# A change to a kernel

A Trainium2 kernel in raw Bass. Each change is traced through the code before it is run; then its result is given, and at the end why.

## The inputs

From the reference program:

~~~python
D_MODEL = 1024
BATCH = 1
SEQ = 512
DEPTH = 2
DEC_BATCH = 8
DEC_SEQ = 8
PAST_LEN = 4096
PAGE_SIZE = 128
N_EVEN = (DEPTH + 1) // 2
N_ODD = DEPTH // 2
CONV_A_DIM = D_MODEL // 2
CONV_A_W = 3
DN_HEADS = 4
DN_HEAD_DIM = (D_MODEL // 2) // DN_HEADS
DN_DIM = DN_HEADS * DN_HEAD_DIM
DN_CONV_W = 4
DN_CHUNK = 64
EVEN_IN = 3 * CONV_A_DIM + 4 * DN_DIM + 2 * DN_HEADS
RET_HEADS = 8
RET_QK_DIM = D_MODEL // RET_HEADS
RET_V_DIM = 2 * D_MODEL // RET_HEADS
RET_CHUNK = 64
ODD_IN = 2 * D_MODEL + 4 * D_MODEL
ROPE_BASE = 10000.0
D_FF = ((-(-8 * D_MODEL // 3) + 255) // 256) * 256
EPS = 1e-6
GN_EPS = 1e-5
kernel_name = "hybrid_conv_deltanet_retention_step"
F32 = jnp.float32
_drawn_inputs = setup_inputs
def setup_inputs(seed: int = 0) -> dict:
    key = jax.random.key(seed)
    ks = jax.random.split(key, 32)
    nrm = lambda k, shape, s: jax.random.normal(k, shape, F32) * s
    dt = jnp.exp(jax.random.uniform(ks[10], (N_EVEN, DN_HEADS), F32, np.log(1e-3), np.log(1e-1)))
    return {
        "x_prompt": nrm(ks[0], (BATCH, SEQ, D_MODEL), 1.0),
        "x_sample": nrm(ks[1], (DEC_BATCH, DEC_SEQ, D_MODEL), 1.0),
        "state_conv_a": nrm(ks[2], (N_EVEN, DEC_BATCH, CONV_A_W - 1, CONV_A_DIM), 1.0),
        "state_conv_qkv": nrm(ks[3], (N_EVEN, DEC_BATCH, DN_CONV_W - 1, 3 * DN_DIM), 1.0),
        "state_delta": nrm(ks[4], (N_EVEN, DEC_BATCH, DN_HEADS, DN_HEAD_DIM, DN_HEAD_DIM), 0.1),
        "state_ret": nrm(ks[5], (N_ODD, DEC_BATCH, RET_HEADS, RET_QK_DIM, RET_V_DIM), 1.0),
        "norm_mix": 1.0 + nrm(ks[6], (DEPTH, D_MODEL), 0.02),
        "norm_ffn": 1.0 + nrm(ks[7], (DEPTH, D_MODEL), 0.02),
        "final_norm": 1.0 + nrm(ks[8], (D_MODEL,), 0.02),
        "even_w_in": nrm(ks[9], (N_EVEN, D_MODEL, EVEN_IN), D_MODEL ** -0.5),
        "even_conv_a": nrm(ks[11], (N_EVEN, CONV_A_W, CONV_A_DIM), CONV_A_W ** -0.5),
        "even_conv_qkv": nrm(ks[12], (N_EVEN, DN_CONV_W, 3 * DN_DIM), DN_CONV_W ** -0.5),
        "even_a_log": jnp.log(jax.random.uniform(ks[13], (N_EVEN, DN_HEADS), F32, 1.0, 16.0)),
        "even_dt_bias": dt + jnp.log(-jnp.expm1(-dt)),
        "even_dn_norm": 1.0 + nrm(ks[14], (N_EVEN, DN_HEAD_DIM), 0.02),
        "even_w_out": nrm(ks[15], (N_EVEN, D_MODEL, D_MODEL), D_MODEL ** -0.5),
        "odd_w_in": nrm(ks[16], (N_ODD, D_MODEL, ODD_IN), D_MODEL ** -0.5),
        "odd_gn_g": 1.0 + nrm(ks[17], (N_ODD, 2 * D_MODEL), 0.02),
        "odd_gn_b": nrm(ks[18], (N_ODD, 2 * D_MODEL), 0.02),
        "odd_w_out": nrm(ks[19], (N_ODD, 2 * D_MODEL, D_MODEL), (2 * D_MODEL) ** -0.5),
        "ffn_w_gate": nrm(ks[20], (DEPTH, D_MODEL, D_FF), D_MODEL ** -0.5),
        "ffn_w_up": nrm(ks[21], (DEPTH, D_MODEL, D_FF), D_MODEL ** -0.5),
        "ffn_w_down": nrm(ks[22], (DEPTH, D_FF, D_MODEL), D_FF ** -0.5),
    }
def setup_inputs(seed=0):
    import zlib
    import numpy as np
    out = dict(_drawn_inputs(seed))
    spreads = {}
    factors = {'norm_ffn': 3.006,
     'final_norm': 2.991,
     'even_dn_norm': 6.645,
     'odd_gn_g': 6.752,
     'odd_gn_b': 6.799}
    for name, (base, spread) in spreads.items():
        noise = np.random.default_rng([zlib.crc32(name.encode()), seed]).standard_normal(out[name].shape)
        drawn = base * np.exp(spread * noise) if base else spread * noise
        out[name] = __import__('jax').numpy.asarray(drawn.astype(out[name].dtype))
    for name, factor in factors.items():
        out[name] = (out[name] * factor).astype(out[name].dtype)
    return out
~~~

## The kernel

This version passes the check below. Parts that the changes do not touch are left out, as marked.

~~~python
from contextlib import ExitStack
import numpy as np
import concourse.bass as bass
from concourse import mybir
F32 = mybir.dt.float32
F32R = mybir.dt.float32r
ALU = mybir.AluOpType
ACT = mybir.ActivationFunctionType
ds = bass.ds
P = 128
D = 1024
KT = D // P
TP = 512
NB, LS = 8, 8
TS = NB * LS
T = TP + TS
HALF = T // 2
NC = TP // P
CA = D // 2
DN_H, DN_D = 4, 128
RET_H, RET_V = 8, 256
EVEN_IN = 3 * CA + 4 * DN_H * DN_D + 2 * DN_H
ODD_IN = 6 * D
FF = 2816
FT = FF // P
PAST = 4096
WA, WQ = 3, 4
EPS, GN_EPS = 1e-6, 1e-5
ROPE_BASE = 10000.0
PADA = WA - 1 + TP + NB * (LS + WA - 1)
PADQ = WQ - 1 + TP + NB * (LS + WQ - 1)
NA, NQ = PADA - (WA - 1), PADQ - (WQ - 1)
SA, SQ = WA - 1 + TP, WQ - 1 + TP
PHASES = {
# ... lines 35 to 48 left out
PLAIN = {"even": 7, "even_end": 5, "odd": 6, "odd_end": 4}
DOWN = (8, 8, FT - 16)
FIRST = (2, 0, 1)
RAW_LAG, SPLIT_LAG = 3, 2
class Plan:
    def __init__(self):
        self.unit0, self.mark0, self.raw0, self.pair0 = {}, {}, {}, {}
        units, marks, raws, pairs = 0, 0, [0] * 4, [0] * 2
        seen_raw, seen_split, self.ends = [], [], []
        for name, (count, raw, split, pair) in PHASES.items():
            self.unit0[name], self.mark0[name] = units, marks
            self.raw0[name], self.pair0[name] = list(raws), list(pairs)
            for i in range(count):
                self.ends += [marks + i * self.marks(name) + self.unit_mark(name, j) + 1 for j in range(len(raw))]
            units += count * len(raw)
            marks += count * self.marks(name)
            raws = [n + count * raw.count(s) for s, n in enumerate(raws)]
            pairs = [n + count * pair.count(s) for s, n in enumerate(pairs)]
            seen_raw += list(raw) * count
            seen_split += list(split) * count
        assert tuple(seen_split[:len(FIRST)]) == FIRST
        for seen, lag in ((seen_raw, RAW_LAG), (seen_split, SPLIT_LAG)):
            assert all(len(set(seen[n:n + lag])) == len(seen[n:n + lag]) for n in range(len(seen)))
    def marks(self, phase):
        _, raw, _, pair = PHASES[phase]
        return len(raw) if phase[:4] == "down" else len(pair)
    def unit_mark(self, phase, j):
        plain = PLAIN.get(phase, 99)
        return j if j < plain else plain + 4 * (j - plain) + 3
    def sum_mark(self, phase, n):
        return 3 * n + 2 if phase[:4] == "down" else n
    def split_free(self, phase, i, j, again=False):
        k = j - SPLIT_LAG
        if k >= 0:
            return self.mark0[phase] + i * self.marks(phase) + self.unit_mark(phase, k) + 1
        if self.unit0[phase] + j < len(FIRST):
            return 1
        back = self.mark0[phase] - self.ends[self.unit0[phase] + k]
        if PHASES[phase][0] > 1:
            inside = self.marks(phase) - 1 - self.unit_mark(phase, k + len(PHASES[phase][1]))
            back = inside if again else min(back, inside)
        return self.mark0[phase] + i * self.marks(phase) - back
    def unit(self, phase, i, j):
        return self.unit0[phase] + i * len(PHASES[phase][1]) + j
    def landed(self, phase, i, j):
        raw = PHASES[phase][1]
        s = raw[j]
        return s, (i * raw.count(s) + self.raw0[phase][s] + raw[:j + 1].count(s)) * 16
    def split_slot(self, phase, j):
        return PHASES[phase][2][j]
    def summed(self, phase, i, n):
        return self.mark0[phase] + i * self.marks(phase) + self.sum_mark(phase, n) + 1
    def pair(self, phase, n):
        return PHASES[phase][3][n]
    def drained(self, phase, i, n):
        pair = PHASES[phase][3]
        return i * pair.count(pair[n]) + self.pair0[phase][pair[n]] + pair[:n].count(pair[n])
class Steps:
    def __init__(self, sem, names):
        self.sem, self.names, self.at = sem, names, 0
    def done(self, ins, name):
        assert self.names[self.at % len(self.names)] == name, (name, self.names[self.at % len(self.names)])
        self.at += 1
        ins.then_inc(self.sem, 1)
    def wait(self, eng, i, name):
        eng.wait_ge(self.sem, i * len(self.names) + self.names.index(name) + 1)
MASKS = (1, 2, 4, 8, 16, 32, 64)
def constants():
    j, i = np.arange(P)[:, None], np.arange(P)[None, :]
    same = (j // LS == i // LS)[:TS, :TS]
    def padded(a):
        return np.pad(a, ((0, P - a.shape[0]), (0, 0)))
# ... lines 121 to 126 left out
    pos = np.concatenate([np.arange(TP), np.tile(PAST + np.arange(LS), NB)]).astype(np.float32)
    inv = (ROPE_BASE ** (-np.arange(P // 2) / (P // 2))).astype(np.float32)
    ang = (inv[:, None] * pos[None, :]).astype(np.float32).astype(np.float64)
    odd = np.concatenate([np.tile(np.cos(ang), (2, 1)), np.concatenate([-np.sin(ang), np.sin(ang)])], axis=1)
    heads = []
    for h in range(RET_H):
# ... lines 133 to 135 left out
        inner = np.tile(gamma ** (np.arange(P) + 1.0), (P, 1))
        inner_s = np.tile(gamma ** (np.arange(TS) % LS + 1.0), (P, 1))
        kdec = gamma ** (P - 1.0 - np.arange(P))[:, None]
        kdec_s = gamma ** (LS - 1.0 - np.arange(P) % LS)[:, None]
        cdec = np.tile([[gamma ** float(P), gamma ** float(LS)]], (P, 1))
# ... lines 141 to 143 left out
COL_NORM = (0, 16, 8, 24, 32)
COL_GN_G, COL_GN_B = 40, 56
ROWS_1 = 72
COL_CONV_A, COL_CONV_Q, COL_DN = ROWS_1, ROWS_1 + WA * 4, ROWS_1 + WA * 4 + WQ * 12
ROWS_2 = WA * 4 + WQ * 12 + 1
_LATER = tuple(s for s in MASKS if s > 1)
A_PE = ("ab_t", "gcum")
A_ACT = ("abs", "exp", "nega", "ln", "beta", "kdec")
A_DVE = ("zero", "gate", "sum", "ad", "relu", "softplus", "neg", "g", "gc0", "gc")
E_PE = ("rows", "l2k", "kk", "l2q", "tk", "kq", "tv", "P1", *(f"{a}{s}" for s in _LATER for a in "PQ"),
        "u0", "Rs", "S0", "o0", "R1", "u1", "S1", "o1", "R2", "u2", "us", "S2", "o2", "R3", "u3", "S3", "o3",
        "os", "onorm", "Ss")
E_ACT = ("gr", "eg", "ks", "k_sq", "dt_lo", "dm_lo", "k_ln", "k_inv", "dm", "dt", "qs", "q_sq", "vs", "q_ln", "q_inv",
         *(f"p{s}" for s in _LATER), "yah", "uu0", "uu1", "uu2", "us_", "uu3", "o_sq", "o_ln", "o_inv", "ybh")
E_DVE = ("pw", "gate", "pre_k", "ck0", "ck1", "ck2", "ck", "pre_v", "bg", "pre_q",
# ... lines 159 to 162 left out
E_POOL = ("df", "dtm", "b1", "b2", "kbg", "km", "b4", "b8", "qg", "b16", "b32", "b64", "um")
O_PE = ("att", "tk", "tv0", "tv1", "kv", "op", "os", "mean", "var", "kvs")
O_ACT = ("kdt", "v0", "v1", "osq", "oln", "oinv", "yh0", "yh1")
O_DVE = ("tk", "rk", "tq", "rq", "qg", "att", "r0", "r1", "r2", "r3", "of_p", "of_s", "o_both", "cen", "sq_both",
         "on0", "y0", "on1", "y1", "yl0", "yl1", "rs")
O_POOL = ("kdm",)
def build(nc, x_prompt, x_sample, state_conv_a, state_conv_qkv, state_delta, state_ret, norm_mix, norm_ffn,
# ... lines 170 to 173 left out
    plan = Plan()
    ctx = ExitStack()
    with ctx:
        def sb(stack, name, shape, dt=F32):
            return stack.enter_context(nc.sbuf_tensor(name, [P] + shape, dt))
        def sem(name):
            return ctx.enter_context(nc.semaphore(name))
# ... lines 181 to 195 left out
        acc = ctx.enter_context(nc.psum_tensor("acc", [P, 2, 2, 512], F32))
        mx = ctx.enter_context(nc.psum_tensor("mx", [P, 4, 512], F32))
# ... lines 198 to 246 left out
            ch = sb(m, "ch", [3 * P + 4])
# ... lines 248 to 270 left out
        s_co, s_ch = sem("odd_consts_in"), sem("head_decays_in")
# ... lines 272 to 274 left out
        multiplied = sem("multiplied")
        drained = [sem("drained_0"), sem("drained_1")]
        s_setup_t, s_setup_c = sem("setup_transposed"), sem("setup_copied")
        s_eps = sem("constants_set")
        q_sq, q_ss, q_sum, q_std, q_rs, q_xf, q_hi = (sem("norm_" + n) for n in (
            "squared", "added", "summed", "log", "inverse", "scaled", "hi"))
        q_lo = [sem("norm_lo_even"), sem("norm_lo_odd")]
        f_hi, f_lo = sem("ffn_hi"), sem("ffn_lo")
        state_in, state_free = sem("state_in"), sem("state_sent")
        ret_in, ret_free, o_start = sem("ret_in"), sem("ret_sent"), sem("odd_head_begun")
        rows_turned, rows_copied, rows_sent = sem("rows_turned"), sem("rows_copied"), sem("rows_sent")
        y_norm, y_row, y_sent = sem("y_normed"), sem("y_row_ready"), [sem("y_sent_0"), sem("y_sent_1")]
        e_pe, e_act, e_dve, e_pool = (Steps(sem("even_" + n), N) for n, N in (
            ("tensor", E_PE), ("scalar", E_ACT), ("vector", E_DVE), ("gpsimd", E_POOL)))
        a_pe, a_act, a_dve = (Steps(sem("gates_" + n), N) for n, N in (
            ("tensor", A_PE), ("scalar", A_ACT), ("vector", A_DVE)))
        o_pe, o_act, o_dve, o_pool = (Steps(sem("odd_" + n), N) for n, N in (
            ("tensor", O_PE), ("scalar", O_ACT), ("vector", O_DVE), ("gpsimd", O_POOL)))
        block_ = ctx.enter_context(nc.Block())
        def pair_view(p):
            return acc[:, p, :, 0:HALF]
        def halves(a):
            return a.rearrange("p (a n) -> p a n", a=2)
        def chunks(a):
            return a.rearrange("p (c n) -> p c n", n=P)
        def sample_pad(buf, pre, pad):
            return buf[:, pre + TP:pad].rearrange("p (b n) -> p b n", b=NB)
        def seqs(a):
            return a.rearrange("p (b n) -> p b n", b=NB)
        def emptied(eng, phase, i, n):
            eng.wait_ge(drained[plan.pair(phase, n)], plan.drained(phase, i, n) + 1)
        def outputs_at(buf, at, stride):
            return buf[:, at:at + NB * stride].rearrange("p (b n) -> p b n", b=NB)[:, :, 0:LS]
        def diagonal(buf):
            return buf[:, :].rearrange("p (b n) -> p b n", b=NB)[:, :, 0:LS]
        def each_chunk(a):
            return a.unsqueeze(1).to_broadcast([P, NC, P])
        def state_in_wait(eng, i):
            eng.wait_ge(state_in, 16 * (i + 1))
        def wcol(w, col, n=P):
            return w.rearrange("(k p) c -> p k c", p=P)[:, :, ds(col, n)]
        w_e, w_o, w_eo, w_oo = even_w_in[0], odd_w_in[0], even_w_out[0], odd_w_out[0]
        E_K, E_Q, E_UNITS = 4 * CA, 3 * CA, (5 * CA, 6 * CA, CA, 2 * CA, 0)
        O_K, O_Q, O_UNITS = D, 0, (2 * D, 2 * D + P, 4 * D, 4 * D + P)
        def load(sp, phase, i, j, dst, src, slots=1):
            s, _ = plan.landed(phase, i, j)
            if slots:
                sp.wait_ge(w_ready, plan.unit(phase, i, j) + slots)
            sp.dma_start(dst(raw[:, s, :]), src).then_inc(raw_in[s], 16)
        def by_kt(n=KT):
            return lambda r: r[:, 0:n * P].rearrange("p (k c) -> p k c", k=n)
        def two_rows(r):
            return r.rearrange("p (k c) -> p k c", k=2)
        def split_hi(act, phase, i, j, n=KT, again=False):
            s, there = plan.landed(phase, i, j)
            d = plan.split_slot(phase, j)
            act.wait_ge(raw_in[s], there)
            act.wait_ge(multiplied, plan.split_free(phase, i, j, again))
            nc.scalar.activation(w_hi[:, d, 0:n * P], raw[:, s, 0:n * P], ACT.Copy).then_inc(hi_ready, 1)
        def split_lo(pool, phase, i, j, n=KT, again=False):
            s, d = plan.landed(phase, i, j)[0], plan.split_slot(phase, j)
            pool.wait_ge(hi_ready, plan.unit(phase, i, j) + 1)
            nc.gpsimd.tensor_tensor(w_lo[:, d, 0:n * P], raw[:, s, 0:n * P], w_hi[:, d, 0:n * P].bitcast(F32),
                                    ALU.subtract).then_inc(w_ready, 1)
        def product(pe, out, whi, wlo, mhi, mlo, first, last):
            for n, (w, mv) in enumerate(((whi, mhi), (whi, mlo), (wlo, mhi))):
                for h in range(2):
                    ins = nc.tensor.matmul(out[:, h, :], w, mv[:, h * HALF:(h + 1) * HALF],
                                           start=first and n == 0, stop=last and n == 2)
            return ins
        def unit(pe, phase, i, j, a=0, b=KT, wait_norm=None):
            d, p = plan.split_slot(phase, j), plan.pair(phase, j)
            if a == 0:
                pe.wait_ge(w_ready, plan.unit(phase, i, j) + 1 + RAW_LAG)
                pe.wait_ge(drained[p], plan.drained(phase, i, j))
            for k in range(a, b):
                hi, lo = w_hi[:, d, k * P:(k + 1) * P], w_lo[:, d, k * P:(k + 1) * P]
                if wait_norm is None:
                    ins = product(pe, pair_view(p), hi, lo, xn_hi[:, k, :], xn_lo[:, k, :], k == 0, k == KT - 1)
                    continue
                pe.wait_ge(q_hi, wait_norm * KT + k + 1)
                for n, (w, mv) in enumerate(((hi, xn_hi), (lo, xn_hi), (hi, xn_lo))):
                    if mv is xn_lo:
                        pe.wait_ge(q_lo[k % 2], (wait_norm * KT + k) // 2 + 1)
                    for half in range(2):
                        ins = nc.tensor.matmul(pair_view(p)[:, half, :], w, mv[:, k, half * HALF:(half + 1) * HALF],
                                               start=k == 0 and n == 0, stop=k == KT - 1 and n == 2)
            if b == KT:
                ins.then_inc(multiplied, 1)
        def two_units(pe, norm, one, other):
            for k in range(KT):
                for phase, j in (one, other):
                    unit(pe, phase, 0, j, k, k + 1, wait_norm=norm)
        def rows_unit(pe, phase, i, j, base, src_hi, src_lo):
            d = plan.split_slot(phase, j)
            pe.wait_ge(w_ready, plan.unit(phase, i, j) + 1 + RAW_LAG)
            for mb in range(4):
                p = plan.pair(phase, base + mb)
                pe.wait_ge(drained[p], plan.drained(phase, i, base + mb))
                for k in range(2):
                    c = (4 * k + mb) * P
                    ins = product(pe, pair_view(p), w_hi[:, d, c:c + P], w_lo[:, d, c:c + P],
                                  src_hi[:, k, :], src_lo[:, k, :], k == 0, k == 1)
                ins.then_inc(multiplied, 1)
        NORM_AFTER = (lambda m: ("x", 0, m), lambda m: ("even_end", 0, PLAIN["even_end"] + m),
                      lambda m: ("down0", m // 2, m % 2), lambda m: ("odd_end", 0, PLAIN["odd_end"] + m),
                      lambda m: ("down1", m // 2, m % 2))
        POOLED = (0, 5, 7, 5, 7)
        def norm_sum(pe, k):
            first = POOLED[k]
            if first:
                pe.wait_ge(q_ss, k * (KT - 1) + first)
                for h in range(2):
                    nc.tensor.matmul(mx[:, h, 0:HALF], ones, n_ss[:, h * HALF:(h + 1) * HALF], start=True, stop=False)
            for t in range(first, KT):
                pe.wait_ge(q_sq, k * KT + t + 1)
                for h in range(2):
                    ins = nc.tensor.matmul(mx[:, h, 0:HALF], ones, n_sq[:, t % 2, h * HALF:(h + 1) * HALF],
                                           start=t == 0, stop=t == KT - 1)
                ins.then_inc(q_sum if t == KT - 1 else q_ss, 1)
        LN_EXP, SILU = "natural_log_exp_and_others", "silu_and_others"
        def load_table(name):
            nc.scalar.preload_act_table_set(name)
        def square(act, k, t):
            emptied(act, *NORM_AFTER[k](t))
            if t >= 2:
                act.wait_ge(q_ss, k * (KT - 1) + t - 1)
            nc.scalar.activation(n_sq[:, t % 2, :], x[:, t, :], ACT.Square).then_inc(q_sq, 1)
        def norm_scalar(act, k, last=False):
            load_table(LN_EXP)
            act.wait_ge(q_sum, k + 1)
            nc.scalar.activation(halves(n_rs[:, :]), mx[:, 0:2, 0:HALF], ACT.Ln, bias=eps[:, 0:1],
                                 scale=1.0 / D).then_inc(q_std, 1)
            act.wait_ge(q_std, k + 1)
            nc.scalar.activation(n_rs[:, :], n_rs[:, :], ACT.Exp, scale=-0.5).then_inc(q_rs, 1)
            if not last:
                for t in range(KT):
                    act.wait_ge(q_xf, k * KT + t + 1)
                    nc.scalar.activation(xn_hi[:, t, :], n_xf[:, t % 4, :], ACT.Copy).then_inc(q_hi, 1)
        def add_square(pool, k, t):
            pool.wait_ge(q_sq, k * KT + t + 1)
            if t == 0:
                nc.gpsimd.tensor_copy(n_ss[:, :], n_sq[:, 0, :]).then_inc(q_ss, 1)
            else:
                pool.wait_ge(q_ss, k * (KT - 1) + t)
                nc.gpsimd.tensor_tensor(n_ss[:, :], n_ss[:, :], n_sq[:, t % 2, :], ALU.add).then_inc(q_ss, 1)
        def low_part(eng, k, t):
            eng.wait_ge(q_hi, k * KT + t + 1)
            engine = nc.gpsimd if t % 2 else nc.vector
            engine.tensor_tensor(xn_lo[:, t, :], n_xf[:, t % 4, :], xn_hi[:, t, :].bitcast(F32),
                                 ALU.subtract).then_inc(q_lo[t % 2], 1)
        def norm_gpsimd(pool, k):
            for t in range(1, KT, 2):
                low_part(pool, k, t)
        def norm_vector(dve, k, last=False):
            dve.wait_ge(q_rs, k + 1)
            for t in range(KT):
# ... lines 432 to 435 left out
                nc.vector.scalar_tensor_tensor(out=dst, in0=x[:, t, :], scalar=g, in1=n_rs[:, :], op0=ALU.mult,
                                               op1=ALU.mult).then_inc(y_norm if last else q_xf, 1)
                if not last and t % 2 == 1:
                    low_part(dve, k, t - 1)
# ... lines 440 to 443 left out
        def add_to_x(dve, phase, i, n, m):
            p = plan.pair(phase, n)
            dve.wait_ge(multiplied, plan.summed(phase, i, n))
            dst = x[:, m, :] if isinstance(m, int) else x[:, m, :].rearrange("p a n -> p (a n)")
            nc.vector.tensor_tensor(halves(dst), pair_view(p), halves(dst), ALU.add).then_inc(drained[p], 1)
        def ffn_tensor(pe, layer):
            up, down, k = f"up{layer}", f"down{layer}", 2 * layer + 1
            with pe.Fori(0, FT // 2) as i:
                for t in range(2):
                    unit(pe, up, i, 2 * t, wait_norm=k if t == 0 else None)
                    unit(pe, up, i, 2 * t + 1)
            pe.wait_ge(f_lo, (layer + 1) * FT - 1)
            with pe.Fori(0, KT // 2) as i:
                for t in range(2):
                    p = plan.pair(down, t)
                    pe.wait_ge(drained[p], plan.drained(down, i, t))
                    for j in range(3):
                        d = plan.split_slot(down, 3 * t + j)
                        pe.wait_ge(w_ready, plan.unit(down, i, 3 * t + j) + 1 + RAW_LAG)
                        for q in range(DOWN[j]):
# ... lines 464 to 466 left out
                            ins = product(pe, pair_view(p), w_hi[:, d, q * P:(q + 1) * P],
                                          w_lo[:, d, q * P:(q + 1) * P], h_hi[:, k2, :], h_lo[:, k2, :],
                                          k2 == 0, k2 == FT - 1)
                        ins.then_inc(multiplied, 1)
        def down_size(j):
            return DOWN[j % 3]
        def ahead(split, eng, phase, i, j, n=lambda j: KT):
            m = len(PHASES[phase][1])
            if j < m:
                split(eng, phase, i, j, n(j))
            else:
                split(eng, phase, i + 1, j - m, n(j - m), again=True)
        EVEN_END = (0, 1, 2, 3, ("up0", 0, 0), 4, 5, 6, ("up0", 0, 1), 7)
        ODD_END = (0, 1, 2, 3, ("up1", 0, 0), 4, 5, 6, ("up1", 0, 1), 7)
        def squares_while_splitting(eng, split, step, k, sequence):
            for what in sequence:
                if isinstance(what, int):
                    if what < POOLED[k] or step is square:
                        step(eng, k, what)
                else:
                    split(eng, *what)
        def ffn_scalar(act, layer):
            up, down = f"up{layer}", f"down{layer}"
            load_table(SILU)
            with act.Fori(0, FT // 2) as i:
                for t in range(2):
                    act.wait_ge(multiplied, plan.summed(up, i, 2 * t))
                    act.wait_ge(drained[1], plan.drained(up, i, 2 * t + 1))
                    nc.scalar.activation(halves(f_g[:, :]), pair_view(0), ACT.Silu).then_inc(drained[0], 1)
                    ahead(split_hi, act, up, i, 2 * t + 2)
                    ahead(split_hi, act, up, i, 2 * t + 3)
                    act.wait_ge(drained[1], plan.drained(up, i, 2 * t + 1) + 1)
                    nc.scalar.activation(h_hi[:, ds(i * 2 + t, 1), :].rearrange("p a n -> p (a n)"), f_h[:, :],
                                         ACT.Copy).then_inc(f_hi, 1)
            with act.Fori(0, KT // 2 - 1) as i:
                for j in range(6):
                    ahead(split_hi, act, down, i, j + 2, down_size)
        def ffn_gpsimd(pool, layer):
            up, down = f"up{layer}", f"down{layer}"
            with pool.Fori(0, FT // 2) as i:
                for j in range(4):
                    ahead(split_lo, pool, up, i, j + 2)
            with pool.Fori(0, KT // 2 - 1) as i:
                for j in range(6):
                    ahead(split_lo, pool, down, i, j + 2, down_size)
        def ffn_end(layer):
            down, i = f"down{layer}", KT // 2 - 1
            rest = [(down, i, j, down_size(j)) for j in range(2, 6)]
            after = [("odd_kq", 0, 0), ("odd_kq", 0, 1)] if layer == 0 else []
            return [rest[0], 0, 1, rest[1], 2, 3, rest[2], 4, 5, rest[3], 6, *after, 7]
# ... lines 517 to 533 left out
        C_ATT, C_ATT_S, C_IN, C_IN_S, C_KD = 0, P, P + TS, 2 * P + TS, 2 * P + 2 * TS
        kdec_p, kdec_s = ch[:, C_KD:C_KD + 1], ch[0:TS, C_KD + 1:C_KD + 2]
        cdec_p, cdec_s = ch[:, C_KD + 2:C_KD + 3], ch[:, C_KD + 3:C_KD + 4]
        def evacuate_odd(act, phase, i, n, a, b, scale):
            p = plan.pair(phase, n)
            act.wait_ge(multiplied, plan.summed(phase, i, n))
            nc.scalar.activation(halves(a[:, :]), pair_view(p), ACT.Copy, scale=scale)
            nc.scalar.activation(halves(b[0:64, :]), acc[64:128, p, :, 0:HALF], ACT.Copy, scale=scale)
            nc.scalar.activation(halves(b[64:128, :]), acc[0:64, p, :, 0:HALF], ACT.Copy, scale=scale)\
                .then_inc(drained[p], 1)
        def odd_scalar(act, phase, i, h, last=False):
            def evac(j, out, func):
                act.wait_ge(multiplied, plan.summed(phase, i, j))
                nc.scalar.activation(halves(out), pair_view(plan.pair(phase, j)), func)\
                    .then_inc(drained[plan.pair(phase, j)], 1)
            e = o_pe
            w = PLAIN[phase]
            load_table(SILU)
            ahead(split_hi, act, phase, i, 1)
            evac(0, va[:, 0, :], ACT.Copy)
            ahead(split_hi, act, phase, i, 2)
            e.wait(act, h, "tk")
            act.wait_ge(s_ch, 16 * (h + 1))
            nc.scalar.activation(kdt[:, 0:NC, :], chunks(mx[:, 2, :]), ACT.Copy, scale=kdec_p)
            o_act.done(nc.scalar.activation(kdt[0:TS, NC, :], mx[0:TS, 3, 0:P], ACT.Copy, scale=kdec_s), "kdt")
            e.wait(act, h, "tv0")
            nc.scalar.activation(vtok[:, 0:NC, 0:P], chunks(mx[:, 0, :]), ACT.Copy)
            o_act.done(nc.scalar.activation(vtok[0:TS, NC, 0:P], mx[0:TS, 1, 0:P], ACT.Copy), "v0")
            evac(1, va[:, 1, :], ACT.Copy)
            ahead(split_hi, act, phase, i, 3)
            e.wait(act, h, "tv1")
            nc.scalar.activation(vtok[:, 0:NC, P:2 * P], chunks(mx[:, 2, :]), ACT.Copy)
            o_act.done(nc.scalar.activation(vtok[0:TS, NC, P:2 * P], mx[0:TS, 3, 0:P], ACT.Copy), "v1")
            evac(2, gs[:, 0, :], ACT.Silu)
            ahead(split_hi, act, phase, i, 4)
            evac(3, gs[:, 1, :], ACT.Silu)
            load_table(LN_EXP)
            o_dve.wait(act, h, "cen")
            o_act.done(nc.scalar.activation(osq[:, :, :], of[:, :, :], ACT.Square), "osq")
            ahead(split_hi, act, phase, i, 5)
            e.wait(act, h, "var")
            o_act.done(nc.scalar.activation(halves(orv[:, :]), mx[:, 2:4, 0:HALF], ACT.Ln, bias=eps[:, 1:2],
                                            scale=1.0 / RET_V), "oln")
            o_act.wait(act, h, "oln")
            o_act.done(nc.scalar.activation(orv[:, :], orv[:, :], ACT.Exp, scale=-0.5), "oinv")
            if not last:
                evacuate_odd(act, phase, i, 4, ka, kb, P ** -0.5)
                ahead(split_hi, act, phase, i, w)
            for d in range(2):
                o_dve.wait(act, h, f"y{d}")
                o_act.done(nc.scalar.activation(oyh[:, d, :], of[:, d, :], ACT.Copy), f"yh{d}")
            if not last:
                evacuate_odd(act, phase, i, 5, qa, qb, 1.0)
                ahead(split_hi, act, phase, i, w + 1)
            o_dve.wait(act, h, "rs")
            act.dma_start(ret_s[0].rearrange("b h k v -> h k b v")[ds(h, 1)].rearrange("a k b v -> k (a b) v"),
                          r_s[:, :, :]).then_inc(ret_free, 16)
            act.dma_start(ret_p[0, 0][ds(h, 1)].rearrange("a k v -> k (a v)"), rst[:, NC - 1, :]).then_inc(ret_free, 16)
            if not last:
                ahead(split_hi, act, phase, i, w + 2)
        def odd_vector(dve, phase, i, h):
            def step(ins, name):
                o_dve.done(ins, name)
                o_dve.wait(dve, h, name)
            nc.vector.tensor_copy(gnw[:, 0, :], cols[:, COL_GN_G:COL_GN_G + 16].rearrange("p (h g) -> p h g", g=2)
                                  [:, ds(h, 1), :].rearrange("p a g -> p (a g)"))
            nc.vector.tensor_copy(gnw[:, 1, :], cols[:, COL_GN_B:COL_GN_B + 16].rearrange("p (h g) -> p h g", g=2)
                                  [:, ds(h, 1), :].rearrange("p a g -> p (a g)")).then_inc(o_start, 1)
            dve.wait_ge(s_co, 16)
            for n in range(2):
                dve.wait_ge(drained[plan.pair(phase, n)], plan.drained(phase, i, n))
            for a, b, out, n in ((ka, kb, rk, "k"), (qa, qb, rq, "q")):
                nc.vector.tensor_tensor(t1[:, :], a[:, :], co[:, 0, :], ALU.mult)
                step(nc.vector.tensor_tensor(t2[:, :], b[:, :], co[:, 1, :], ALU.mult), "t" + n)
                step(nc.vector.tensor_tensor(out[:, :], t1[:, :], t2[:, :], ALU.add), "r" + n)
            dve.wait_ge(s_ch, 16 * (h + 1))
            nc.vector.tensor_tensor(chunks(rqg[:, 0:TP]), chunks(rq[:, 0:TP]), each_chunk(ch[:, C_IN:C_IN + P]),
                                    ALU.mult)
# ... lines 612 to 652 left out
            for m in range(KT):
                add_to_x(dve, phase, i, PLAIN[phase] + m, m)
        def odd_tensor(pe, phase, i, h, last=False):
            def mm(out, lhs, rhs, start=True, stop=True):
                return nc.tensor.matmul(out, lhs, rhs, start=start, stop=stop)
            def at(a, c):
                return a[:, c * P:(c + 1) * P]
            def turn(src, bank, name):
                for c in range(NC):
                    nc.tensor.transpose(mx[:, bank, c * P:(c + 1) * P], at(src, c), ident)
                o_pe.done(nc.tensor.transpose(mx[0:TS, bank + 1, 0:P], src[:, TP:T], ident), name)
            def sums(bank, src):
                for half in range(2):
                    ins = mm(mx[:, bank + half, 0:HALF], ones, src[:, half * HALF:(half + 1) * HALF])
                return ins
            def U(j, a=0, b=KT):
                unit(pe, phase, i, j, a, b)
# ... lines 670 to 728 left out
        def odd_gpsimd(pool, phase, i, h, last=False):
            ahead(split_lo, pool, phase, i, 1)
            ahead(split_lo, pool, phase, i, 2)
            o_act.wait(pool, h, "kdt")
            o_pool.done(nc.gpsimd.tensor_tensor(kdm[0:TS, :, :], kdt[0:TS, NC, :].unsqueeze(1).to_broadcast([TS, NB, P]),
                                                block[0:TS, :].unsqueeze(2).to_broadcast([TS, NB, P]), ALU.mult), "kdm")
            for j in (3, 4, 5) if last else range(3, 9):
                ahead(split_lo, pool, phase, i, j)
        @block_.sync
        def _(sp):
# ... lines 739 to 758 left out
            def even_rows(phase, i, j, h):
                load(sp, phase, i, PLAIN[phase] + j, two_rows, w_eo.rearrange("(g r p) n -> r p g n", g=2, p=P)
                     [ds(h, 1), :, :, j * 512:(j + 1) * 512].rearrange("a p g n -> p (a g) n"))
            def even_head(phase, i, h, last=False):
                for j, col in enumerate(E_UNITS):
                    load(sp, phase, i, j, by_kt(), wcol(w_e, col + h * P), slots={3: 2, 4: 0}.get(j, 1))
                    if j == 2:
                        sp.wait_ge(state_free, 32 * h + 1)
                        sp.dma_start(s_s[:, :, :], state_delta[0].rearrange("b h k v -> h k b v")[ds(h, 1)]
                                     .rearrange("a k b v -> k (a b) v")).then_inc(state_in, 16)
                if not last:
                    load(sp, phase, i, 5, by_kt(), wcol(w_e, E_K + P + h * P))
                    load(sp, phase, i, 6, by_kt(), wcol(w_e, E_Q + P + h * P))
                for j in range(2):
                    even_rows(phase, i, j, h)
            def head_decays(h):
                sp.dma_start(ch[:, :], c_heads[ds(h, 1)].rearrange("a p n -> p (a n)")).then_inc(s_ch, 16)
            def odd_head(phase, i, h, last=False):
                for j, col in enumerate(O_UNITS):
                    load(sp, phase, i, j, by_kt(), wcol(w_o, col + h * 2 * P))
                    if j == 1:
                        sp.wait_ge(ret_free, 32 * h + 1)
                        sp.dma_start(r_s[:, :, :], state_ret[0].rearrange("b h k v -> h k b v")[ds(h, 1)]
                                     .rearrange("a k b v -> k (a b) v")).then_inc(ret_in, 16)
                if not last:
                    load(sp, phase, i, 4, by_kt(), wcol(w_o, O_K + P + h * P))
                    load(sp, phase, i, 5, by_kt(), wcol(w_o, O_Q + P + h * P))
                for j in range(2):
                    load(sp, phase, i, PLAIN[phase] + j, two_rows, w_oo.rearrange("(r g p) n -> r p g n", g=2, p=P)
                         [ds(h, 1), :, :, j * 512:(j + 1) * 512].rearrange("a p g n -> p (a g) n"))
                if not last:
                    o_dve.wait(sp, h, "rs")
                    head_decays(h + 1)
# ... lines 792 to 796 left out
            for layer in range(2):
# ... lines 798 to 802 left out
                        load(sp, up, i, 2 * t + 1, by_kt(), wcol(wu, i * 2 * P + t * P))
                with sp.Fori(0, KT // 2) as i:
                    for t in range(2):
                        for j in range(3):
                            load(sp, down, i, 3 * t + j, by_kt(DOWN[j]),
                                 wd.rearrange("(k p) c -> p k c", p=P)[:, 8 * j:8 * j + DOWN[j], ds(i * 2 * P + t * P, P)])
                if layer == 0:
                    load(sp, "odd_kq", 0, 0, by_kt(), wcol(w_o, O_K))
                    load(sp, "odd_kq", 0, 1, by_kt(), wcol(w_o, O_Q))
                    sp.wait_ge(o_start, 1)
                    head_decays(0)
                    with sp.Fori(0, RET_H - 1) as i:
                        odd_head("odd", i, i)
                    odd_head("odd_end", 0, RET_H - 1, last=True)
            for c in range(NC + 1):
                sp.wait_ge(y_row, c + 1)
                dst = y_prompt[0, c * P:(c + 1) * P, :] if c < NC else y_sample.rearrange("b t d -> (b t) d")
                n = P if c < NC else TS
                sp.dma_start(dst, y_out[0:n, c % 2, :]).then_inc(y_sent[c % 2], 16)
            sp.wait_ge(y_sent[0], 16 * 3)
            sp.wait_ge(y_sent[1], 16 * 2)
            sp.wait_ge(state_free, 32 * DN_H + 1)
            sp.wait_ge(ret_free, 32 * RET_H + 1)
            sp.wait_ge(rows_sent, 16 * 8)
        def evacuate_conv(act, phase, i, n, buf):
            p = plan.pair(phase, n)
            act.wait_ge(multiplied, plan.summed(phase, i, n))
            nc.scalar.activation(buf[:, WQ - 1:WQ - 1 + HALF], acc[:, p, 0, 0:HALF], ACT.Copy)
            nc.scalar.activation(buf[:, WQ - 1 + HALF:SQ], acc[:, p, 1, 0:TP - HALF], ACT.Copy)
            nc.scalar.activation(sample_pad(buf, WQ - 1, PADQ)[:, :, WQ - 1:], seqs(acc[:, p, 1, TP - HALF:HALF]),
                                 ACT.Copy).then_inc(drained[p], 1)
        def even_scalar(act, phase, i, h, last=False):
            def inverse_root(name, bank, scale):
                e_act.done(nc.scalar.activation(halves(std[:, :]), mx[:, bank:bank + 2, 0:HALF], ACT.Ln,
                                                bias=eps[:, 0:1], scale=scale), name + "_ln")
                e_act.wait(act, h, name + "_ln")
                e_act.done(nc.scalar.activation(std[:, :], std[:, :], ACT.Exp, scale=-0.5), name + "_inv")
            def copy_p(s):
                e_pe.wait(act, h, f"P{s}")
                if s <= 4:
                    nc.scalar.activation(pp[0:TS, TP:T], mx[0:TS, 1, 0:TS], ACT.Copy)
                e_act.done(nc.scalar.activation(pp[:, 0:TP], mx[:, 0, :], ACT.Copy), f"p{s}")
# ... lines 845 to 879 left out
            load_table(SILU)
            act.wait_ge(multiplied, plan.summed(phase, i, 1))
            nc.scalar.activation(halves(zs[:, :]), pair_view(plan.pair(phase, 1)), ACT.Silu)\
                .then_inc(drained[plan.pair(phase, 1)], 1)
# ... lines 884 to 886 left out
            copy_p(4)
            act.wait_ge(multiplied, plan.summed(phase, i, 2))
            nc.scalar.activation(halves(gcs[:, :]), pair_view(plan.pair(phase, 2)), ACT.Copy)\
                .then_inc(drained[plan.pair(phase, 2)], 1)
# ... lines 891 to 927 left out
        def _(act):
            for t in range(1, KT, 2):
                act.wait_ge(multiplied, plan.summed("x", 0, t))
                nc.scalar.activation(x[:, t, 0:TP], acc[:, 1, 0, :], ACT.Copy)
                nc.scalar.activation(x[:, t, TP:T], acc[:, 1, 1, 0:TS], ACT.Copy).then_inc(drained[1], 1)
# ... lines 933 to 938 left out
            norm_scalar(act, 0)
            act.wait_ge(multiplied, plan.summed("ab", 0, 0))
            nc.scalar.activation(halves(yf[:, :]), pair_view(1), ACT.Copy).then_inc(drained[1], 1)
            a_dve.wait(act, 0, "ad")
# ... lines 943 to 965 left out
                dst_p = conv_a_p[0, 0] if n == 0 else conv_qkv_p[0, 0][:, (n - 1) * CA:n * CA]
                dst_s = (conv_a_s[0] if n == 0 else conv_qkv_s[0][:, :, (n - 1) * CA:n * CA])
                act.dma_start(dst_p, out_rows[0:k, n, :]).then_inc(rows_sent, 16)
                act.dma_start(dst_s.rearrange("b w c -> (b w) c"), out_rows[k:k + k * NB, n, :]).then_inc(rows_sent, 16)
            act.wait_ge(rows_sent, 16 * 8)
            act.wait_ge(state_free, 32 * DN_H + 1)
            ffn_scalar(act, 0)
            squares_while_splitting(act, split_hi, square, 2, ffn_end(0))
            act.dma_start(co[:, :, :], c_odd.rearrange("p (a n) -> p a n", a=2)).then_inc(s_co, 16)
            norm_scalar(act, 2)
            evacuate_odd(act, "odd_kq", 0, 0, ka, kb, P ** -0.5)
            split_hi(act, "odd", 0, 0)
            evacuate_odd(act, "odd_kq", 0, 1, qa, qb, 1.0)
            with act.Fori(0, RET_H - 1) as i:
                odd_scalar(act, "odd", i, i)
            odd_scalar(act, "odd_end", 0, RET_H - 1, last=True)
            squares_while_splitting(act, split_hi, square, 3, ODD_END)
            norm_scalar(act, 3)
            act.wait_ge(ret_free, 32 * RET_H + 1)
            ffn_scalar(act, 1)
            squares_while_splitting(act, split_hi, square, 4, ffn_end(1))
            norm_scalar(act, 4, last=True)
            for c in range(1, NC + 1, 2):
                act.wait_ge(multiplied, plan.summed("y", 0, c))
                if c > 1:
                    act.wait_ge(y_sent[1], 16)
# ... lines 992 to 995 left out
            def w(n):
                return pw[:, n:n + 1]
            def step(ins, name):
                e_dve.done(ins, name)
                e_dve.wait(dve, h, name)
# ... lines 1001 to 1014 left out
            def beta_of(a, b, n):
                return bh[:, a:b].unsqueeze(2).to_broadcast([P, b - a, n])
            def beta_of_sample(n):
                return bh[0:TS, NC:NC + 1].to_broadcast([TS, n])
            def prefix(cbuf, kind, name):
                step(nc.vector.tensor_copy(sample_pad(cbuf, WQ - 1, PADQ)[:, :, 0:3],
                                           pre_q[:, kind, ds(h, 1), :].rearrange("p a (b n) -> p (a b) n", n=3)), name)
# ... lines 1022 to 1072 left out
            def inverse_step(s):
                e_pe.wait(dve, h, f"Q{s}")
                if s <= 4:
                    nc.vector.tensor_tensor(zi[0:TS, TP:T], zi[0:TS, TP:T], mx[0:TS, 1, TS:2 * TS], ALU.subtract)
                    nc.vector.tensor_tensor(xi[0:TS, TP:T], xi[0:TS, TP:T], mx[0:TS, 1, 2 * TS:3 * TS], ALU.subtract)
                e_dve.done(nc.vector.tensor_tensor(zi[:, 0:TP], zi[:, 0:TP], mx[:, 2, :], ALU.subtract), f"z{s}")
                if s < MASKS[-1]:
                    e_dve.done(nc.vector.tensor_tensor(xi[:, 0:TP], xi[:, 0:TP], mx[:, 3, :], ALU.subtract), f"x{s}")
                e_dve.wait(dve, h, f"x{s}" if s < MASKS[-1] else f"z{s}")
# ... lines 1082 to 1160 left out
            def step(ins, name):
                a_dve.done(ins, name)
                a_dve.wait(dve, 0, name)
# ... lines 1164 to 1212 left out
        def even_tensor(pe, phase, i, h, last=False):
            def mm(out, lhs, rhs, start=True, stop=True):
                return nc.tensor.matmul(out, lhs, rhs, start=start, stop=stop)
            def by_chunk(bank, lhs, rhs):
                for c in range(NC):
                    ins = mm(mx[:, bank, c * P:(c + 1) * P], lhs(c), rhs(c))
                return ins
            def at(a, c):
                return a[:, c * P:(c + 1) * P]
            def squares(b, name):
                for half in range(2):
                    ins = mm(mx[:, b + half, 0:HALF], ones, sq[:, half * HALF:(half + 1) * HALF])
                e_pe.done(ins, name)
            def U(j, a=0, b=KT):
                unit(pe, phase, i, j, a, b)
            def next_kq(a, b):
                if last:
                    return
                for n in range(a, b):
                    U(5 + n // KT, n % KT, n % KT + 1)
# ... lines 1233 to 1246 left out
            def level_q(s):
                e_act.wait(pe, h, f"p{s}")
                if s == 2:
                    e_dve.wait(pe, h, "vb")
                ins = by_chunk(2, lambda c: at(xi, c), lambda c: at(pp, c))
                if s < MASKS[-1]:
                    ins = by_chunk(3, lambda c: at(pp, c), lambda c: at(xi, c))
                if s <= 4:
                    mm(mx[0:TS, 1, TS:2 * TS], xi[0:TS, TP:T], pp[0:TS, TP:T])
                    ins = mm(mx[0:TS, 1, 2 * TS:3 * TS], pp[0:TS, TP:T], xi[0:TS, TP:T])
                e_pe.done(ins, f"Q{s}")
# ... lines 1258 to 1337 left out
        def _(pe):
# ... lines 1339 to 1392 left out
                odd_tensor(pe, "odd", i, i)
# ... lines 1394 to 1397 left out
            for c in range(NC + 1):
# ... lines 1399 to 1404 left out
                for t in range(KT):
                    pe.wait_ge(y_norm, t + 1)
                    ins = nc.tensor.transpose(acc[0:n, p, t // 4, (t % 4) * P:(t % 4 + 1) * P],
                                              yT[:, t, c * P:c * P + n], ident)
                ins.then_inc(multiplied, 1)
        def even_gpsimd(pool, phase, i, h, last=False):
            def mask(s):
                n = MASKS.index(s)
                if n >= 2:
                    e_pe.wait(pool, h, f"P{MASKS[n - 2]}")
                    e_dve.wait(pool, h, "x1")
                else:
                    e_dve.wait(pool, h, "A")
                if s <= 4:
                    nc.gpsimd.tensor_tensor(bm[0:TS, n % 2, TP:T], dm[0:TS, TP:T], level[n][0:TS, 0:TS], ALU.mult)
                e_pool.done(nc.gpsimd.tensor_tensor(chunks(bm[:, n % 2, 0:TP]), chunks(dm[:, 0:TP]),
                                                    each_chunk(level[n]), ALU.mult), f"b{s}")
            def step(ins, name):
                e_pool.done(ins, name)
                e_pool.wait(pool, h, name)
# ... lines 1425 to 1457 left out
        def _(pool):
# ... lines 1459 to 1464 left out
            split_lo(pool, "even", 0, 0)
            pool.wait_ge(s_ce, 16)
            with pool.Fori(0, DN_H - 1) as i:
                even_gpsimd(pool, "even", i, i)
            even_gpsimd(pool, "even_end", 0, DN_H - 1, last=True)
            squares_while_splitting(pool, split_lo, add_square, 1, EVEN_END)
            norm_gpsimd(pool, 1)
            ffn_gpsimd(pool, 0)
            squares_while_splitting(pool, split_lo, add_square, 2, ffn_end(0))
            norm_gpsimd(pool, 2)
            split_lo(pool, "odd", 0, 0)
            with pool.Fori(0, RET_H - 1) as i:
                odd_gpsimd(pool, "odd", i, i)
            odd_gpsimd(pool, "odd_end", 0, RET_H - 1, last=True)
            squares_while_splitting(pool, split_lo, add_square, 3, ODD_END)
            norm_gpsimd(pool, 3)
            ffn_gpsimd(pool, 1)
            squares_while_splitting(pool, split_lo, add_square, 4, ffn_end(1))
_INS = ["x_prompt", "x_sample", "state_conv_a", "state_conv_qkv", "state_delta", "state_ret", "norm_mix", "norm_ffn",
        "final_norm", "even_w_in", "even_conv_a", "even_conv_qkv", "even_a_log", "even_dt_bias", "even_dn_norm",
        "even_w_out", "odd_w_in", "odd_gn_g", "odd_gn_b", "odd_w_out", "ffn_w_gate", "ffn_w_up", "ffn_w_down"]
_OUTS = [(1, TP, D), (NB, LS, D), (1, 1, WA - 1, CA), (1, 1, WQ - 1, 3 * CA), (1, 1, DN_H, DN_D, DN_D),
         (1, 1, RET_H, P, RET_V), (1, NB, WA - 1, CA), (1, NB, WQ - 1, 3 * CA), (1, NB, DN_H, DN_D, DN_D),
         (1, NB, RET_H, P, RET_V)]
def kernel(**inputs):
# ... lines 1490 to 1497 left out
    for name, a in arrays.items():
        args.append(nc.dram_tensor(name, a.shape, mybir.dt.from_np(a.dtype), kind="ExternalInput").ap())
    for n, shape in enumerate(_OUTS):
        args.append(nc.dram_tensor(f"out_{n}", shape, F32, kind="ExternalOutput").ap())
# ... lines 1502 to 1505 left out
~~~

## The check

Each version is built for the chip and then run in the instruction-level simulator with its race detector on. The run must end, and the outputs must be finite and agree with the reference within bounds. A version can fail by a data race, a semaphore race, a deadlock, NaN or inf, wrong values, a read of memory that it has not written, or a refusal by the build. The simulator fills memory that was never written with NaN and refuses most reads of bytes that still belong to an earlier tile.

## Change 1, to the kernel above

~~~diff
--- before.py
+++ after.py
@@ -66,6 +66,7 @@
             pairs = [n + count * pair.count(s) for s, n in enumerate(pairs)]
             seen_raw += list(raw) * count
             seen_split += list(split) * count
+        self.slots = seen_split
         assert tuple(seen_split[:len(FIRST)]) == FIRST
         for seen, lag in ((seen_raw, RAW_LAG), (seen_split, SPLIT_LAG)):
             assert all(len(set(seen[n:n + lag])) == len(seen[n:n + lag]) for n in range(len(seen)))
@@ -88,6 +89,10 @@
             inside = self.marks(phase) - 1 - self.unit_mark(phase, k + len(PHASES[phase][1]))
             back = inside if again else min(back, inside)
         return self.mark0[phase] + i * self.marks(phase) - back
+    def first_free(self, phase):
+        n = self.unit0[phase]
+        assert self.slots[n] == self.slots[n - 3] and self.slots[n] not in self.slots[n - 2:n]
+        return self.ends[n - 3]
     def unit(self, phase, i, j):
         return self.unit0[phase] + i * len(PHASES[phase][1]) + j
     def landed(self, phase, i, j):
@@ -281,7 +286,7 @@
         q_lo = [sem("norm_lo_even"), sem("norm_lo_odd")]
         f_hi, f_lo = sem("ffn_hi"), sem("ffn_lo")
         state_in, state_free = sem("state_in"), sem("state_sent")
-        ret_in, ret_free, o_start = sem("ret_in"), sem("ret_sent"), sem("odd_head_begun")
+        ret_in, ret_free = sem("ret_in"), sem("ret_sent")
         rows_turned, rows_copied, rows_sent = sem("rows_turned"), sem("rows_copied"), sem("rows_sent")
         y_norm, y_row, y_sent = sem("y_normed"), sem("y_row_ready"), [sem("y_sent_0"), sem("y_sent_1")]
         e_pe, e_act, e_dve, e_pool = (Steps(sem("even_" + n), N) for n, N in (
@@ -325,11 +330,11 @@
             return lambda r: r[:, 0:n * P].rearrange("p (k c) -> p k c", k=n)
         def two_rows(r):
             return r.rearrange("p (k c) -> p k c", k=2)
-        def split_hi(act, phase, i, j, n=KT, again=False):
+        def split_hi(act, phase, i, j, n=KT, again=False, first=False):
             s, there = plan.landed(phase, i, j)
             d = plan.split_slot(phase, j)
             act.wait_ge(raw_in[s], there)
-            act.wait_ge(multiplied, plan.split_free(phase, i, j, again))
+            act.wait_ge(multiplied, plan.first_free(phase) if first else plan.split_free(phase, i, j, again))
             nc.scalar.activation(w_hi[:, d, 0:n * P], raw[:, s, 0:n * P], ACT.Copy).then_inc(hi_ready, 1)
         def split_lo(pool, phase, i, j, n=KT, again=False):
             s, d = plan.landed(phase, i, j)[0], plan.split_slot(phase, j)
@@ -400,13 +405,15 @@
             if t >= 2:
                 act.wait_ge(q_ss, k * (KT - 1) + t - 1)
             nc.scalar.activation(n_sq[:, t % 2, :], x[:, t, :], ACT.Square).then_inc(q_sq, 1)
-        def norm_scalar(act, k, last=False):
+        def norm_scalar(act, k, last=False, meanwhile=()):
             load_table(LN_EXP)
             act.wait_ge(q_sum, k + 1)
             nc.scalar.activation(halves(n_rs[:, :]), mx[:, 0:2, 0:HALF], ACT.Ln, bias=eps[:, 0:1],
                                  scale=1.0 / D).then_inc(q_std, 1)
             act.wait_ge(q_std, k + 1)
             nc.scalar.activation(n_rs[:, :], n_rs[:, :], ACT.Exp, scale=-0.5).then_inc(q_rs, 1)
+            if meanwhile:
+                split_hi(act, *meanwhile, first=True)
             if not last:
                 for t in range(KT):
                     act.wait_ge(q_xf, k * KT + t + 1)
@@ -598,7 +605,7 @@
             nc.vector.tensor_copy(gnw[:, 0, :], cols[:, COL_GN_G:COL_GN_G + 16].rearrange("p (h g) -> p h g", g=2)
                                   [:, ds(h, 1), :].rearrange("p a g -> p (a g)"))
             nc.vector.tensor_copy(gnw[:, 1, :], cols[:, COL_GN_B:COL_GN_B + 16].rearrange("p (h g) -> p h g", g=2)
-                                  [:, ds(h, 1), :].rearrange("p a g -> p (a g)")).then_inc(o_start, 1)
+                                  [:, ds(h, 1), :].rearrange("p a g -> p (a g)"))
             dve.wait_ge(s_co, 16)
             for n in range(2):
                 dve.wait_ge(drained[plan.pair(phase, n)], plan.drained(phase, i, n))
@@ -809,8 +816,6 @@
                 if layer == 0:
                     load(sp, "odd_kq", 0, 0, by_kt(), wcol(w_o, O_K))
                     load(sp, "odd_kq", 0, 1, by_kt(), wcol(w_o, O_Q))
-                    sp.wait_ge(o_start, 1)
-                    head_decays(0)
                     with sp.Fori(0, RET_H - 1) as i:
                         odd_head("odd", i, i)
                     odd_head("odd_end", 0, RET_H - 1, last=True)
@@ -972,9 +977,9 @@
             ffn_scalar(act, 0)
             squares_while_splitting(act, split_hi, square, 2, ffn_end(0))
             act.dma_start(co[:, :, :], c_odd.rearrange("p (a n) -> p a n", a=2)).then_inc(s_co, 16)
-            norm_scalar(act, 2)
+            act.dma_start(ch[:, :], c_heads[0]).then_inc(s_ch, 16)
+            norm_scalar(act, 2, meanwhile=("odd", 0, 0))
             evacuate_odd(act, "odd_kq", 0, 0, ka, kb, P ** -0.5)
-            split_hi(act, "odd", 0, 0)
             evacuate_odd(act, "odd_kq", 0, 1, qa, qb, 1.0)
             with act.Fori(0, RET_H - 1) as i:
                 odd_scalar(act, "odd", i, i)
@@ -1471,8 +1476,8 @@
             norm_gpsimd(pool, 1)
             ffn_gpsimd(pool, 0)
             squares_while_splitting(pool, split_lo, add_square, 2, ffn_end(0))
+            split_lo(pool, "odd", 0, 0)
             norm_gpsimd(pool, 2)
-            split_lo(pool, "odd", 0, 0)
             with pool.Fori(0, RET_H - 1) as i:
                 odd_gpsimd(pool, "odd", i, i)
             odd_gpsimd(pool, "odd_end", 0, RET_H - 1, last=True)
~~~

### Trace

1. Hunks in order.
 - `Plan.__init__` keeps `self.slots = seen_split`, after the loop over phases.
 - New `first_free(phase)`: an assert on w_hi/w_lo slots, then returns `self.ends[n - 3]`, a value of `multiplied`.
 - Semaphore `o_start` goes.
 - `split_hi` gains `first`, which selects the `multiplied` threshold.
 - `norm_scalar` gains `meanwhile`: a split after the Exp into `n_rs` and before the xn_hi copies.
 - `odd_vector`: the second gnw copy loses its increment.
 - SP: `sp.wait_ge(o_start, 1)` and `head_decays(0)` go.
 - ACT: a DMA of `c_heads[0]` into `ch` on s_ch, before norm 2; the odd unit 0 split moves from after the first kq evacuation into norm 2.
 - GpSimd: `split_lo("odd", 0, 0)` moves ahead of `norm_gpsimd(2)`.

2. Bookkeeping. Let n = unit0["odd"]. "odd_kq" supplies units n-2 and n-1 (SP loads j = 0, 1), so n-3 is the last unit of down0 (i = 3, j = 5). The list of splits is complete when stored. For a "down" phase `marks` is the raw length and `unit_mark` returns j (PLAIN gives 99), so ends[n-3] is mark0["odd_kq"], the count after the last down0 mark. The assert needs slots[n] == slots[n-3]. The PHASES lines are left out. Existing asserts make two neighbouring slots differ; w_hi appears to rotate through three slots, with FIRST = (2, 0, 1), but the equality itself cannot be read. If it holds, the slot's last reader is the last down0 product, and the two odd_kq units use other slots.

3. Is `multiplied >= ends[n-3]` enough for overwriting w_hi and w_lo? That mark is put on the last matmul of unit n-3. The Trainium skill (TensorE page) states that matmuls complete in program order, so its increment covers the earlier ones. The old threshold was the end of unit n-2, which is later but not needed for this slot. split_lo waits `hi_ready >= n + 1`, posted after that wait, so w_lo is covered too. The old hi slot content was also read by split_lo of n-3; GpSimd finished this before PE could multiply unit n-3, since PE waits w_ready n-3+1+3. Closed.

4. Does raw for odd unit 0 arrive? SP load waits `w_ready >= n + 1`. The count after lo of unit v is v+4 (PE waits unit+1+RAW_LAG), so v = n-3 suffices, and that split precedes this point in ffn_end(0). The four raw slots are distinct over 3 units, and waiting for n-3 and all before covers reuse at distance 3 or 4. Had the o_start wait remained, ACT would wait for raw while DVE could not begin the head; with it removed there is no such cycle.

5. Cycle in norm 2? ACT order: Ln, Exp (q_rs), hi split, then the copies that need q_xf. DVE needs only q_rs to start n_xf. GpSimd needs hi_ready n+1 for split_lo, then q_hi for its low parts; ACT posts hi_ready before the copies. DVE ring reuse of n_xf may need odd low parts, and GpSimd reaches them after split_lo. The ACT split needs only down0 and raw. No engine's need points back. hi_ready and w_ready still rise in unit order: both follow odd_kq 1 (in ffn_end) and precede odd 1.

6. s_ch values. ACT's DMA brings 16 for head 0. Consumers wait 16*(h+1). SP's head_decays(h+1) waits o_dve "rs" of head h, and DVE passed `s_ch >= 16*(h+1)` before it, so at h = 0 the first DMA is complete before the second is issued; at h = 6 the value goes from 112 to 128. There are never two in flight, so no wait can be met by mixed increments. The source `c_heads[0]` is P by 3*P+4, as is `ch`. Only SP formerly wrote it, and ACT is an HWDGE issuer.

7. Are the bytes of ch free that early? ch comes from stack `m`, whose surroundings are left out. Before the DMA, ACT runs square(2, 7), which waits for the drain of down0 column 7: all down0 matmuls complete and DVE has added column 7. Hence h_hi, h_lo, f_g and f_h have no pending reader, and even-mixer buffers finished earlier. `co` is sent at the same point under the same cover. What would break it is ch sharing bytes with norm buffers live in norm 2 (n_rs, n_xf, n_sq, n_ss); the printed lines show no such overlap and cannot exclude it.

8. What else did o_start hold back? SP's whole odd_head(0), including the r_s load after unit j = 1. Raw loads are closed by step 4. The r_s load waits for the load of n+1 to pass `w_ready >= n + 2`, meaning lo of odd_kq 0, which ffn_end places before item 7; column 7 of down0 may still be running. ACT waits `ret_free >= 32 * RET_H + 1` before FFN 1, so r_s probably shares bytes with FFN buffers.

9. Is r_s guarded otherwise? SP has `sp.wait_ge(ret_free, 32 * h + 1)`, which is 1 at h = 0. Each head adds 32 from two DMAs, and the final totals are 257, so a separate increment of 1 exists in a left-out line. Its place decides whether this wait by itself makes r_s safe. It is the same form as `state_free` with 32*h+1, where the even heads have no begun-signal at all. The printed lines show a guard and no hole in it; its timing cannot be read.

10. Removed o_start waits elsewhere: none printed. gnw readers sit after later DVE steps ("rk" and so on), each with its own wait, and ACT never reads gnw in the printed lines. Copy splits between Exp and Copy need no table change, as the Trainium skill (ScalarE page) says cheap functions such as copy appear in every set.

11. Weighing. Slot reuse, counts and ordering close. The riskiest new access is the earlier r_s load; next is the ch DMA, closed by square(2, 7)'s drain wait. If either fails, a data race would be the first fault; a false slot assert would be a build refusal. The forecast is a pass, with that reserve.

Verdict before the run: it passes the check (chance of passing: 75 in 100).

### Result

The version passed the check.

## Why change 1 passed

A near version deadlocked:

~~~text
DeadlockException: Deadlock detected!
simulate(): machine quiescent with 32 timeline(s) still parked — deadlock:
  core 0 I-1192: parked on SemWait { wait: SyncWait { sync_type: semaphore, id: 111, ant_name: Some("raw_in_2"), wait_mode: sem_ge_imm, wait_value: Some(512), wait_reg: None }, receive_overhead_ns: 4 }
  core 0 I-2558: parked on SemWait { wait: SyncWait { sync_type: semaphore, id: 127, ant_name: Some("norm_hi"), wait_mode: sem_ge_imm, wait_value: Some(17), wait_reg: None }, receive_overhead_ns: 7 }
[cut]
~~~

From that version to this one:

~~~diff
--- before.py
+++ after.py
@@ -287,5 +287,5 @@
         f_hi, f_lo = sem("ffn_hi"), sem("ffn_lo")
         state_in, state_free = sem("state_in"), sem("state_sent")
-        ret_in, ret_free, o_start = sem("ret_in"), sem("ret_sent"), sem("odd_head_begun")
+        ret_in, ret_free = sem("ret_in"), sem("ret_sent")
         rows_turned, rows_copied, rows_sent = sem("rows_turned"), sem("rows_copied"), sem("rows_sent")
         y_norm, y_row, y_sent = sem("y_normed"), sem("y_row_ready"), [sem("y_sent_0"), sem("y_sent_1")]
@@ -606,5 +606,5 @@
                                   [:, ds(h, 1), :].rearrange("p a g -> p (a g)"))
             nc.vector.tensor_copy(gnw[:, 1, :], cols[:, COL_GN_B:COL_GN_B + 16].rearrange("p (h g) -> p h g", g=2)
-                                  [:, ds(h, 1), :].rearrange("p a g -> p (a g)")).then_inc(o_start, 1)
+                                  [:, ds(h, 1), :].rearrange("p a g -> p (a g)"))
             dve.wait_ge(s_co, 16)
             for n in range(2):
@@ -817,6 +817,4 @@
                     load(sp, "odd_kq", 0, 0, by_kt(), wcol(w_o, O_K))
                     load(sp, "odd_kq", 0, 1, by_kt(), wcol(w_o, O_Q))
-                    sp.wait_ge(o_start, 1)
-                    head_decays(0)
                     with sp.Fori(0, RET_H - 1) as i:
                         odd_head("odd", i, i)
@@ -980,4 +978,5 @@
             squares_while_splitting(act, split_hi, square, 2, ffn_end(0))
             act.dma_start(co[:, :, :], c_odd.rearrange("p (a n) -> p a n", a=2)).then_inc(s_co, 16)
+            act.dma_start(ch[:, :], c_heads[0]).then_inc(s_ch, 16)
             norm_scalar(act, 2, meanwhile=("odd", 0, 0))
             evacuate_odd(act, "odd_kq", 0, 0, ka, kb, P ** -0.5)
~~~

The place that could most easily break is the early split of odd unit 0. `split_hi(act, *meanwhile, first=True)` now stands in front of the norm 2 copies that raise `q_hi`, and it first waits on `raw_in`.

In the near version SP issued that load only after `sp.wait_ge(o_start, 1)`. The increment sat in `odd_vector`, after norm 2 on the Vector queue. There `low_part(dve, 2, 0)` needs `q_hi` at 2*8+0+1 = 17, which only ACT's first copy posts.

The message fits: a park on `raw_in_2` at 512 (32 landings), likely this split, and a park on `norm_hi` at 17, which may be Vector's `low_part` or the Tensor engine's first odd_kq product. The printed text names no engine.

This version drops the SP wait, so the load needs only `w_ready >= n + 1` (n being that odd unit), met once `split_lo` of the last down0 unit is done. The decays now come from ACT's own `act.dma_start(ch[:, :], c_heads[0])`, which waits on nothing later.

Before the change the wait was harmless: `split_hi(act, "odd", 0, 0)` followed `norm_scalar(act, 2)` and the first evacuation, so all norm copies were already issued.

The deciding rule comes from the code: no queue may wait for an event that needs a later instruction of that same queue.

The trace in hindsight. The forecast was right. Steps 4 and 5 decided it: step 4 names the exact cycle the near version met, and step 5 shows nothing the split needs points back to ACT's later copies. Step 4 leaves out the link through `q_hi` at 17.

Recounted: `ends[n - 3]` is the down0 start plus 24, 16*7 = 112 before the last decay load, 32*8+1 = 257.

Steps 2, 7, 8 and 9 rested partly on left-out lines: the slot equality, the place of `ch`, the bytes under `r_s`, and the first `ret_free` increment. The build settles the slot assert. The clean race-detector run settles the overlap doubts for the simulator; a chip run was not run.

To carry over. When a split or copy is moved earlier on a queue, trace its load back through the issuing queue's waits, and check that none needs an increment that the moved instruction now holds up.
